# A change to a kernel

A Trainium2 kernel in raw Bass. Each change is traced through the code before it is run; then its result is given, and at the end why.

## The inputs

From the reference program:

~~~python
D_MODEL = 1024
BATCH = 1
SEQ = 512
DEPTH = 1
CHUNK = 64
Q_BLOCK = 128
N_HEADS = 8
HEAD_DIM = 64
ATTN_WIDTH = N_HEADS * 2 * HEAD_DIM
POOL_WINDOWS = (2, 4, 8, 16)
POOL_GROUP = 128
N_POOL_GROUPS = len(POOL_WINDOWS)
POOL_WIDTH = N_POOL_GROUPS * POOL_GROUP
IN_WIDTH = 3 * ATTN_WIDTH + POOL_WIDTH
N_BRANCHES = 2
N_BUCKETS = 32
MAX_DISTANCE = 128
MEM_LEN = 256
X_HEADS = 4
X_HEAD_DIM = D_MODEL // X_HEADS
N_EXPERTS = 32
TOP_K = 4
D_FF = D_MODEL
SWIGLU_ALPHA = 1.702
SWIGLU_LIMIT = 7.0
MOE_BLOCK = 128
EPS = 1e-6
kernel_name = "hybrid_diffattn_pool_moe_chunk_causal"
_drawn_inputs = setup_inputs
def setup_inputs(seed: int = 0) -> dict:
    key = jax.random.key(seed)
    ks = iter(jax.random.split(key, 40))
    L = DEPTH
    f32 = jnp.float32
    def nrm(shape, scale):
        return jax.random.normal(next(ks), shape, f32) * scale
    def gain(shape):
        return 1.0 + nrm(shape, 0.05)
    return {
        "x": nrm((BATCH, SEQ, D_MODEL), 1.0),
        "mem": nrm((BATCH, MEM_LEN, D_MODEL), 1.0),
        "norm_mix_g": gain((L, D_MODEL)),
        "w_in": nrm((L, D_MODEL, IN_WIDTH), D_MODEL ** -0.5),
        "lambda_q1": nrm((L, HEAD_DIM), 0.1),
        "lambda_k1": nrm((L, HEAD_DIM), 0.1),
        "lambda_q2": nrm((L, HEAD_DIM), 0.1),
        "lambda_k2": nrm((L, HEAD_DIM), 0.1),
        "rel_bias": nrm((N_BUCKETS, N_HEADS), 0.5),
        "subln_g": gain((L, 2 * HEAD_DIM)),
        "w_attn_up": nrm((L, ATTN_WIDTH, D_MODEL), ATTN_WIDTH ** -0.5),
        "pool_mix": nrm((L, N_POOL_GROUPS, POOL_GROUP, POOL_GROUP), POOL_GROUP ** -0.5),
        "pool_scale": 1.0 + nrm((L, POOL_WIDTH), 0.1),
        "w_pool_up": nrm((L, POOL_WIDTH, D_MODEL), POOL_WIDTH ** -0.5),
        "w_gate": nrm((L, D_MODEL, N_BRANCHES * D_MODEL), D_MODEL ** -0.5),
        "b_gate": nrm((L, N_BRANCHES * D_MODEL), 0.1),
        "w_out": nrm((L, D_MODEL, D_MODEL), D_MODEL ** -0.5),
        "norm_x_g": gain((L, D_MODEL)),
        "norm_mem_g": gain((L, D_MODEL)),
        "w_xq": nrm((L, D_MODEL, D_MODEL), D_MODEL ** -0.5),
        "w_xkv": nrm((L, D_MODEL, 2 * D_MODEL), D_MODEL ** -0.5),
        "w_xo": nrm((L, D_MODEL, D_MODEL), D_MODEL ** -0.5),
        "norm_ffn_g": gain((L, D_MODEL)),
        "w_router": nrm((L, D_MODEL, N_EXPERTS), D_MODEL ** -0.5),
        "b_router": nrm((L, N_EXPERTS), 0.01),
        "w_gu": nrm((L, N_EXPERTS, D_MODEL, 2 * D_FF), D_MODEL ** -0.5),
        "b_gu": nrm((L, N_EXPERTS, 2 * D_FF), 0.01),
        "w_down": nrm((L, N_EXPERTS, D_FF, D_MODEL), D_FF ** -0.5),
        "b_down": nrm((L, N_EXPERTS, D_MODEL), 0.01),
        "final_norm_g": gain((D_MODEL,)),
    }
def setup_inputs(seed=0):
    import zlib
    import numpy as np
    out = dict(_drawn_inputs(seed))
    spreads = {}
    factors = {'norm_x_g': 4.396, 'b_gu': 8.0, 'b_down': 8.0}
    for name, (base, spread) in spreads.items():
        noise = np.random.default_rng([zlib.crc32(name.encode()), seed]).standard_normal(out[name].shape)
        drawn = base * np.exp(spread * noise) if base else spread * noise
        out[name] = __import__('jax').numpy.asarray(drawn.astype(out[name].dtype))
    for name, factor in factors.items():
        out[name] = (out[name] * factor).astype(out[name].dtype)
    return out
~~~

## The kernel

This version passes the check below. Parts that the changes do not touch are left out, as marked.

~~~python
import math
from contextlib import ExitStack
import concourse.bass as bass
from concourse import mybir
from concourse.alu_op_type import AluOpType as ALU
F32 = mybir.dt.float32
F32R = mybir.dt.float32r
BF16 = mybir.dt.bfloat16
I32 = mybir.dt.int32
U32 = mybir.dt.uint32
ACT = mybir.ActivationFunctionType
AX = mybir.AxisListType
P = 128
D = 1024
KT = D // P
T = 512
TT = T // P
# ... lines 18 to 20 left out
PAD = 16
# ... lines 22 to 24 left out
E = 32
TOPK = 4
CAP = 96
EXTRA = T * TOPK // CAP
BLOCKS = E + EXTRA + 1
# ... lines 30 to 35 left out
RING = 4
# ... lines 37 to 64 left out
CHUNKS, DENSE_UNITS = plan_chunks()
# ... lines 66 to 84 left out
    at = 0
# ... lines 86 to 90 left out
def build(nc, A, out):
    with ExitStack() as ctx:
        def at(name, kb, shape, dt=F32):
            return nc.alloc_sbuf_tensor_at(name, shape, dt, offset=SB0 + int(kb * KB))
# ... lines 95 to 103 left out
        def sem(name):
            return ctx.enter_context(nc.semaphore(name))
# ... lines 106 to 129 left out
        X = at("X", 160, [P, TT, D])
# ... lines 131 to 145 left out
        zeros = at("zeros", 200, [P, D])
        junk_mem = at("junk_mem", 200, [P, D])
        junk_x = at("junk_x", 200, [P, D])
        qxT = at("qxT", 176, [P, KT, T])
        pT = at("pT", 192, [P, 2, 2, T])
# ... lines 151 to 161 left out
        sig = at("sig", 112, [CAP, D])
        lin = at("lin", 116, [CAP, D])
        hid = at("hid", 120, [CAP, D])
# ... lines 165 to 171 stand in the diff
        ones = small("ones", [P, P], BF16)
        lower = small("lower", [P, P], BF16)
        vecT = small("vecT", [P, 53])
# ... lines 175 to 189 left out
            late[0] += (size + 31) // 32 * 32
            return nc.alloc_sbuf_tensor_at(name, shape, dt, offset=SB0 + here)
        sel_gu = at("sel_gu", 182, [3 * E, CAP], BF16)
# ... lines 193 to 203 stand in the diff
        top8 = later("top8", [P, TT, 8])
        topi = later("topi", [P, TT, 8], U32)
        topif = later("topif", [P, TT, TOPK])
        hot = later("hot", [P, TT, TOPK, E])
# ... lines 208 to 212 left out
        base = later("base", [P, E])
        chosenb = later("chosenb", [P, TT, E], BF16)
        nth = later("nth", [P, TT, E])
        logitT = at("logitT", 202, [E, T])
        assert late[0] <= 204 * KB
        late[0] = 192 * KB
        picked = later("picked", [P, TT, TOPK, E])
        destf = later("destf", [P, TT * TOPK])
# ... lines 221 to 227 stand in the diff
        iota_s = at("iota_s", 150, [P, CAP])
        first_sel = at("first_sel", 140, [P, 2, TT, CAP])
        brt = at("brt", 149, [P, E])
        esum = at("esum", 149.25, [P, 2, TT])
        biasrep = at("biasrep", 152, [P, HEADS, RELW])
        vecs = at("vecs", 144, [53, P])
        lamrow = at("lamrow", 145, [P, 4, HD])
        lamjunk = at("lamjunk", 146.5, [P, 2, HD])
        relrow = at("relrow", 147, [P, E, HEADS])
# ... lines 237 to 245 stand in the diff
        act_emptied, dve_emptied = sem("act_emptied"), sem("dve_emptied")
        x_in = [sem(f"x_in{t}") for t in range(TT)]
        vecs_in, lam_in, rel_in, first_in, poolw_in, mem_in, x_again, wr_in = (
            sem(n) for n in ("vecs_in", "lam_in", "rel_in", "first_in", "poolw_in", "mem_in", "x_again", "wr_in"))
        gains_in, braw_in = sem("gains_in"), sem("braw_in")
        const_step, const_ready = sem("const_step"), sem("const_ready")
        chain = sem("chain")
        vec_ps, vec_ready = sem("vec_ps"), sem("vec_ready")
        sq_done, norm_ready, turned, turn_hi, turn_lo = (
            sem(n) for n in ("sq_done", "norm_ready", "turned", "turn_hi", "turn_lo"))
        lam_dots, lam_exp = sem("lam_dots"), sem("lam_exp")
        biasrep_ready, biasrep_out = sem("biasrep_ready"), sem("biasrep_out")
        bias_in, bias_masked = sem("bias_in"), sem("bias_masked")
        pool_ready, pool_ps, mix_ready, mix_hi, mix_lo = (
            sem(n) for n in ("pool_ready", "pool_ps", "mix_ready", "mix_hi", "mix_lo"))
        logits_ps, z_ready, neg_ready, exp_ready, w_ready, wT_ps, wT_ready, av_ps, av_read, asq_ready = (
            sem(n) for n in ("logits_ps", "z_ready", "neg_ready", "exp_ready", "w_ready", "wT_ps", "wT_ready",
                             "av_ps", "av_read", "asq_ready"))
        a_normed, aT_ps, aT_hi, aT_lo = (sem(n) for n in ("a_normed", "aT_ps", "aT_hi", "aT_lo"))
        merged_f, merged_h, merged_l = sem("merged_f"), sem("merged_h"), sem("merged_l")
        xl_ps, xneg, xexp, xp_ready, xpT_ps, xpT_ready, xo_ps, xo_hi, xo_lo = (
            sem(n) for n in ("xl_ps", "xneg", "xexp", "xp_ready", "xpT_ps", "xpT_ready", "xo_ps", "xo_hi", "xo_lo"))
        bias3_ready, hf_ready, hf_stored, hfT_ps, hfT_ready = (
            sem(n) for n in ("bias3_ready", "hf_ready", "hf_stored", "hfT_ps", "hfT_ready"))
        rl_ps, top_sub, top_exp, chosen_ready, rank_ps, count_ps, dest_ready, ctl_ready = (
            sem(n) for n in ("rl_ps", "top_sub", "top_exp", "chosen_ready", "rank_ps", "count_ps", "dest_ready",
                             "ctl_ready"))
        table_zeroed, table_filled, table_in = sem("table_zeroed"), sem("table_filled"), sem("table_in")
        late_const = sem("late_const")
        out_first, xo_first = sem("out_first"), sem("xo_first")
        rlT_ps, rlT_ready = sem("rlT_ps"), sem("rlT_ready")
        first_sel_ready, first_ps, first_ready = sem("first_sel_ready"), sem("first_ps"), sem("first_ready")
        zeros_ready = sem("zeros_ready")
        idx_copied, gathered, x_turned, x_hi, x_ready = (
            sem(n) for n in ("idx_copied", "gathered", "x_turned", "x_hi", "x_ready"))
        sel_gu_ready, sel_dn_ready, gu_biased, dn_biased = (
            sem(n) for n in ("sel_gu_ready", "sel_dn_ready", "gu_biased", "dn_biased"))
# ... lines 283 to 289 stand in the diff
        NORM_X, NORM_MEM, NORM_HX, NORM_FFN, NORM_OUT = range(5)
        SQ_BEFORE = {NORM_X: 0, NORM_MEM: TT, NORM_HX: TT + 2, NORM_FFN: 2 * TT + 2}
        W = {"q": (A["w_in"][0], 0), "k": (A["w_in"][0], D), "v": (A["w_in"][0], 2 * D), "u": (A["w_in"][0], 3 * D),
# ... lines 293 to 296 left out
        MAIN, TAIL = DENSE_UNITS - 4, DENSE_UNITS
# ... lines 298 to 304 left out
        def _(sp):
            for t in range(TT):
                sp.dma_start(x_raw[:, t, :], A["x"][0, t * P:(t + 1) * P, :]).then_inc(x_in[t], 16)
            sp.wait_ge(vecs_in, 16 * len(VEC_ROWS))
            def dense_unit(u):
                ch, half = UNITS[u]
                w, col = W[ch.name]
                if u >= RING:
                    sp.wait_ge(lo_done, u - RING + 1)
                src = w[half * 512:half * 512 + 512, col + ch.c * 512:col + ch.c * 512 + 512]
                dst = raw[:, u % RING, :].rearrange("p (k n) -> p k n", k=4)
                sp.dma_start(dst, src.rearrange("(k p) n -> p k n", p=P)).then_inc(raw_landed[u % RING], 16)
            for u in range(DENSE_UNITS):
                dense_unit(u)
            def gate_up_unit(e, k, m, lo_value=None):
                src = A["w_gu"][0][bass.ds(e, 1), k * P:(k + 1) * P, :].rearrange("a p n -> p (a n)")
                if lo_value is not None:
                    sp.wait_ge(lo_done, lo_value)
                sp.dma_start(raws[m % RAWS], src).then_inc(raw_landed[m % RAWS], 16)
            def down_unit(e, j, m, lo_value):
                src = A["w_down"][0][bass.ds(e, 1), 2 * j * P:(2 * j + 2) * P, :].rearrange(
                    "a (k p) n -> p (a k) n", p=P)
                sp.wait_ge(lo_done, lo_value)
# ... lines 328 to 331 left out
            sp.wait_ge(bias3_ready, 1)
# ... lines 333 to 336 left out
            with sp.Fori(1, E) as i:
                for k in range(KT):
                    gate_up_unit(i, k, k + 8, 12 * i + MAIN + k - RAWS + 1)
                for j in range(4):
                    down_unit(i - 1, j, j + 16, 12 * i + MAIN + 8 + j - RAWS + 1)
            for j in range(4):
                down_unit(E - 1, j, j + 8, 12 * E + MAIN + j - RAWS + 1)
            sp.wait_ge(ctl_ready, 1)
            n_over = sp.value_load(ctl[0:1, EXTRA:EXTRA + 1], min_val=0, max_val=EXTRA)
            with sp.If(n_over > 0):
                with sp.Fori(0, n_over) as n:
                    e = sp.value_load(ctl[0:1, bass.ds(n, 1)], min_val=0, max_val=E - 1)
                    for k in range(KT):
# ... lines 350 to 355 stand in the diff
            sp.wait_ge(out_stored, 16 * TT)
        @block.gpsimd
        def _(pool):
            g = nc.gpsimd
            g.memset(ones[:, :], 1.0).then_inc(const_step, 1)
            g.memset(ident[:, :], 0.0).then_inc(const_step, 1)
            pool.wait_ge(const_step, 2)
            g.affine_select(out=ident[:, :], in_=ident[:, :], compare_op=ALU.not_equal, fill=1.0, base=0,
                            pattern=[[-1, P]], channel_multiplier=1).then_inc(const_ready, 1)
            g.affine_select(out=lower[:, :], in_=ones[:, :], compare_op=ALU.is_gt, fill=0.0, base=0,
                            pattern=[[1, P]], channel_multiplier=-1).then_inc(const_ready, 1)
            pool.dma_start(relrow[:, :, :].rearrange("p b h -> p (b h)"), A["rel_bias"].rearrange(
                "(a b) h -> a (b h)", a=1).broadcast_to([P, E * HEADS])).then_inc(rel_in, 16)
            for n, name in enumerate(("lambda_q1", "lambda_k1", "lambda_q2", "lambda_k2")):
                pool.dma_start(lamrow[:, n, :], A[name][0:1, :].broadcast_to([P, HD])).then_inc(lam_in, 16)
            pool.dma_start(first16[:, :, :].rearrange("p g t -> p (g t)"), A["first_means"].broadcast_to([P, 4 * PAD])
# ... lines 372 to 382 left out
            for h in range(HEADS):
                if h >= 2:
                    pool.wait_ge(z_ready, 2 * TT * (h - 1))
                src = bass.AP(tensor=bias_rows.tensor, offset=h * P * RELW + P - 1, ap=[[RELW - 1, P], [1, T]])
                pool.dma_start(relbias[:, h % 2, :], src).then_inc(bias_in, 16)
                pool.wait_ge(bias_in, 16 * (h + 1))
                g.memset(relbias[0:CHUNK, h % 2, T - CHUNK:T], NEG).then_inc(bias_masked, 1)
            pool.wait_ge(av_ps, STEPS)
            g.memset(zeros[:, :], 0.0).then_inc(zeros_ready, 1)
# ... lines 392 to 396 left out
            pool.dma_start(X[:, :, :], A["x"][0].rearrange("(t p) d -> p t d", p=P)).then_inc(x_again, 16)
# ... lines 398 to 401 left out
            pool.wait_ge(xo_ps, 2 * XH)
            pool.dma_start(gain_ffn[:, :], A["norm_ffn_g"][0:1, :].broadcast_to([P, D])).then_inc(gains_in, 16)
            pool.dma_start(gain_out[:, :], A["final_norm_g"].rearrange("(a d) -> a d", a=1).broadcast_to([P, D])
# ... lines 405 to 418 stand in the diff
                   allow_small_or_imprecise_dtypes=True).then_inc(late_const, 1)
            g.memset(pick[:, :], 1.0).then_inc(const_step, 1)
            for n in range(3):
                pool.wait_ge(const_step, 4 + n)
# ... lines 423 to 433 stand in the diff
                                     in_offset=bass.IndirectOffsetOnAxis(ap=idx_cur[:, :], axis=0)
                                     ).then_inc(gathered, 16)
            def select(sel, e, ready, biased=None, used=None):
                pool.wait_ge(const_step, 7)
# ... lines 438 to 443 stand in the diff
                                     in_offset=bass.IndirectOffsetOnAxis(ap=first_idx[:, e:e + 1], axis=0)
                                     ).then_inc(gathered, 16)
            select(sel_gu, 0, sel_gu_ready)
            select(sel_dn, 0, sel_dn_ready)
            pool.wait_ge(hf_stored, 16 * TT)
            gather_first(0)
            pool.wait_ge(x_turned, 1)
# ... lines 451 to 470 stand in the diff
                with pool.Fori(E, n_over + E) as n:
                    e = pool.value_load(ctl[0:1, bass.ds(n - E, 1)], min_val=0, max_val=E - 1)
# ... lines 473 to 485 stand in the diff
            prepared = [0]
            def prep(u):
                act.wait_ge(raw_landed[u % RING], landed(u))
                if u >= RING:
                    act.wait_ge(unit_used, u - RING + 1)
                s.activation(whi[:, u % RING, :], raw[:, u % RING, :], ACT.Copy).then_inc(hi_done, 1)
# ... lines 492 to 500 left out
            def turn_evac(turn, base, hi, gcol):
                for k in range(KT):
                    act.wait_ge(turned, KT * turn + k + 1)
                    s.activation(hi[:, k, :], ps[:, (base + k) % 8, :], ACT.Copy, scale=vecT[:, gcol + k:gcol + k + 1]
                                 ).then_inc(turn_hi, 1)
            def read_chunk(ch, tile, last=4, extra=None, held_back=0):
# ... lines 507 to 509 left out
                for i in range(last):
                    ins = tile(i, ps[:, ch.bank + i, :])
                ins.then_inc(act_emptied, 1)
# ... lines 513 to 537 left out
            for it in range(STEPS + 4):
# ... lines 539 to 546 left out
                if 0 <= st < STEPS:
# ... lines 548 to 551 left out
                    s.activation(wtsT[:, st % 2, 0:kb, :], ps[:, 4 + st % 2, 0:kb * P].rearrange(
                        "p (k q) -> p k q", k=kb), ACT.Copy).then_inc(wT_ready, 1)
# ... lines 554 to 559 left out
                    s.activation(asq[:, :], qa[:, h, qt * P:(qt + 1) * P], ACT.Square,
                                 accum_out=ssa[:, TT * h + qt:TT * h + qt + 1]).then_inc(asq_ready, 1)
            for h in range(HEADS):
# ... lines 563 to 570 stand in the diff
            bg = vec_column("b_gate")
            for ch in OF["g0"]:
                read_chunk(ch, lambda i, b: s.activation(
                    branch[:, 4 * ch.c + i, :], b, ACT.Sigmoid, bias=vecT[:, bg + 4 * ch.c + i:bg + 4 * ch.c + i + 1]))
            for ch in OF["ya"]:
# ... lines 576 to 582 stand in the diff
                    gate1[:, 4 * ch.c + i, :], b, ACT.Sigmoid,
                    bias=vecT[:, bg + 8 + 4 * ch.c + i:bg + 8 + 4 * ch.c + i + 1]))
            gate1_evac(OF["g1"][0])
            mg = vec_column("norm_mem_g")
            for k in range(KT):
                act.wait_ge(turned, KT + k // 2 * 2 + 2)
                s.activation(mThi[:, k, :], ps[:, OF["mt"][0].bank + k // 2, k % 2 * MEM:(k % 2 + 1) * MEM], ACT.Copy,
                             scale=vecT[:, mg + k:mg + k + 1]).then_inc(turn_hi, 1)
# ... lines 591 to 594 left out
            for k in range(KT):
                act.wait_ge(merged_f, k + 1)
                s.activation(mergedhi[:, k, :], branch[:, k, :], ACT.Copy).then_inc(merged_h, 1)
            for ch in OF["xk"]:
                read_chunk(ch, lambda i, b: s.activation(kxT[:, 4 * ch.c + i, :], b[:, 0:MEM], ACT.Copy),
# ... lines 600 to 612 left out
            def cross_out(h):
                for j in range(2):
                    act.wait_ge(xo_ps, 2 * h + j + 1)
                    s.activation(oThi[:, 2 * h + j, :], ps[:, 4 + j, :], ACT.Copy).then_inc(xo_hi, 1)
            for it in range(XH * TT + 1):
# ... lines 618 to 622 left out
                if 0 <= st < XH * TT:
# ... lines 624 to 627 left out
                    s.activation(pT[:, h % 2, :, qt * P:(qt + 1) * P], ps[:, 2 + st % 2, 0:MEM].rearrange(
                        "p (k q) -> p k q", k=2), ACT.Copy).then_inc(xpT_ready, 1)
# ... lines 630 to 639 left out
            for t in range(TT):
                act.wait_ge(hf_ready, t + 1)
                act.dma_start(hf_rows[t * P:(t + 1) * P, :], hf_tile[t]).then_inc(hf_stored, 16)
            for k in range(KT):
                act.wait_ge(hfT_ps, k + 1)
                s.activation(hfT[:, k, :], ps[:, (OF["xo"][0].bank + k) % 8, :], ACT.Copy).then_inc(hfT_ready, 1)
            act.wait_ge(rlT_ps, 1)
            s.activation(logitT[:, :], ps[0:E, OF["xo"][0].bank, :], ACT.Copy).then_inc(rlT_ready, 1)
            prep_to(DENSE_UNITS + RING)
            act.wait_ge(top_sub, 1)
            s.activation(gatew[:, :], gatew[:, :], ACT.Exp).then_inc(top_exp, 1)
            def hi(m, raw_value, used_value):
                act.wait_ge(raw_landed[m % RAWS], raw_value)
                act.wait_ge(unit_used, used_value)
                s.activation(whi[:, m % RING, :], raws[m % RAWS], ACT.Copy).then_inc(hi_done, 1)
            def gate(i1):
                act.wait_ge(glu_ready, i1)
                s.activation(sig[:, :], glu[:, :], ACT.Sigmoid, scale=ALPHA).then_inc(sig_ready, 1)
            def x_part(i1):
                act.wait_ge(x_turned, i1)
                s.activation(xhi[:, :, :], ps[:, 6:8, :].rearrange("p b (k n) -> p (b k) n", n=P)[:, :, 0:CAP], ACT.Copy
                             ).then_inc(x_hi, 1)
            def a_part(i1):
# ... lines 663 to 675 stand in the diff
                if j == 11:
                    gate(1)
                    x_part(2)
                hi(j, moe_landed(j), U + j - RING + 1)
            def block(i, last=False):
                for j in range(4, 12):
                    if j == 7:
                        a_part(i + 0)
                    hi(j + 8, 32 * i + (moe_landed(j + 8) - 32), 12 * i + (MAIN + j - RING + 1))
                gate(i + 1)
                x_part(i + 2)
                for j in range(12, 16):
# ... lines 688 to 699 stand in the diff
                with act.Fori(0, n_over) as n:
                    for j in range(8):
                        hi(j, 32 * n + moe_landed(12 * E + j), 12 * n + (TAIL + 12 * E + j - RING + 1))
                    gate(n + (E + 1))
                    x_part(n + (E + 2))
# ... lines 705 to 713 stand in the diff
                    act.wait_ge(sq_done, 3 * TT + 2 + t)
                s.activation(junk_out[:, :], X[:, t, :], ACT.Square, accum_out=stat[:, NORM_OUT, t:t + 1]
                             ).then_inc(sq_done, 1)
        @block.vector
        def _(dve):
# ... lines 719 to 721 left out
            def link(ins):
                links[0] += 1
                ins.then_inc(chain, 1)
                dve.wait_ge(chain, links[0])
# ... lines 726 to 742 left out
            def norm(which, tiles, dst, src):
                dve.wait_ge(sq_done, SQ_BEFORE[which] + tiles[-1] + 1)
                rstd(stat[:, which, tiles[0]:tiles[-1] + 1], D)
                for t in tiles:
                    v_.tensor_scalar(dst(t), src(t), stat[:, which, t:t + 1], None, ALU.mult).then_inc(norm_ready, 1)
# ... lines 748 to 756 left out
            v_.tensor_scalar(gsub, vecT[:, sub:sub + 1], 1.0 - LAM_INIT, None, ALU.mult).then_inc(vec_ready, 1)
# ... lines 758 to 763 left out
            for n in range(2):
                ins = v_.tensor_tensor_reduce(lamjunk[:, n, :], lamrow[:, 2 * n, :], lamrow[:, 2 * n + 1, :], 1.0, 0.0,
                                              ALU.mult, ALU.add, lam4[:, n:n + 1])
            ins.then_inc(lam_dots, 1)
# ... lines 768 to 770 left out
            for i in range(3):
                ins = v_.memset(padded[i][:, 0:PAD], 0.0)
# ... lines 773 to 777 left out
            for g, w in enumerate(WINDOWS):
                cur, spare = 0, [1, 2]
                ins = v_.tensor_copy(padded[0][:, PAD:], ps[:, ch.bank + g, :])
                if g == len(WINDOWS) - 1:
                    ins.then_inc(dve_emptied, 1)
# ... lines 783 to 801 left out
            for g in range(4):
                dve.wait_ge(pool_ps, g + 1)
                v_.tensor_scalar(mixT[:, g, :], ps[:, OF["pm"][0].bank + g, :], vecT[:, pcol + g:pcol + g + 1], None,
                                 ALU.mult).then_inc(mix_ready, 1)
            dve.wait_ge(mix_ready, 4)
            v_.memset(newton[:, 0, 0:1], 0.0).then_inc(dve_emptied, 1)
            for it in range(STEPS + 3):
                if it < STEPS:
# ... lines 810 to 813 left out
                    for m in range(2):
                        v_.tensor_tensor_reduce(zexp[:, b, m, 0:n], ps[:, 2 * b + m, 0:n], relbias[:, h % 2, T - n:T],
                                                1.0, -3e38, ALU.add, ALU.max, att[:, b, m:m + 1]).then_inc(z_ready, 1)
                    dve.wait_ge(z_ready, 2 * it + 2)
                    v_.tensor_scalar(att[:, b, 2:4], att[:, b, 0:2], -1.0, None, ALU.mult).then_inc(neg_ready, 1)
                st = it - 1
                if 0 <= st < STEPS:
# ... lines 821 to 827 left out
                    v_.scalar_tensor_tensor(out=wts[:, b, 0:n], in0=zexp[:, b, 0, 0:n], scalar=att[:, b, 6:7],
                                            in1=zexp[:, b, 1, 0:n], op0=ALU.mult, op1=ALU.add).then_inc(w_ready, 1)
# ... lines 830 to 837 left out
            for h in range(HEADS):
                o = qa[:, h, :].rearrange("p (q d) -> p q d", q=TT)
                v_.tensor_tensor(o, o, ssa[:, h * TT:(h + 1) * TT].unsqueeze(2).broadcast_to([P, TT, P]),
                                 ALU.mult).then_inc(a_normed, 1)
# ... lines 842 to 851 left out
            for ch in OF["ya"]:
                dve.wait_ge(act_emptied, OF["g0"][ch.c].emptied)
                dve.wait_ge(unit_used, ch.end_unit)
                for i in range(4):
                    c = branch[:, 4 * ch.c + i, :]
                    ins = v_.tensor_tensor(c, ps[:, ch.bank + i, :], c, ALU.mult)
                ins.then_inc(dve_emptied, 1)
# ... lines 859 to 863 left out
            for k in range(KT):
                dve.wait_ge(turn_hi, KT + k // 2 * 2 + 2)
                ins = v_.scalar_tensor_tensor(
                    out=mTlo[:, k, :], in0=ps[:, OF["mt"][0].bank + k // 2, k % 2 * MEM:(k % 2 + 1) * MEM],
                    scalar=vecT[:, mg + k:mg + k + 1], in1=mThi[:, k, :].bitcast(F32), op0=ALU.mult, op1=ALU.subtract)
            ins.then_inc(dve_emptied, 1)
            prep_to(OF["g1"][-1].end_unit + RING)
            for ch in OF["yb"]:
                dve.wait_ge(act_emptied, OF["g1"][ch.c].emptied)
                dve.wait_ge(unit_used, ch.end_unit)
                for i in range(4):
                    c = gate1[:, 4 * ch.c + i, :]
                    ins = v_.tensor_tensor(c, ps[:, ch.bank + i, :], c, ALU.mult)
                ins.then_inc(dve_emptied, 1)
                dve.wait_ge(dve_emptied, ch.emptied)
                prep_to(ch.end_unit + RING)
                for i in range(4):
                    k = 4 * ch.c + i
                    v_.tensor_tensor(branch[:, k, :], branch[:, k, :], gate1[:, k, :], ALU.add).then_inc(merged_f, 1)
# ... lines 883 to 888 left out
            def residual(half, ch, first_done, count):
# ... lines 890 to 893 left out
                for i in range(2):
                    x = X[:, 2 * half + i, :]
                    ins = v_.tensor_tensor(x, ps[:, ch.bank + 2 * i:ch.bank + 2 * i + 2, :].rearrange(
                        "p b n -> p (b n)"), x, ALU.add)
                ins.then_inc(dve_emptied, 1)
# ... lines 899 to 910 left out
            for it in range(XH * TT + 1):
# ... lines 912 to 916 left out
                if 0 <= st < XH * TT:
                    dve.wait_ge(xexp, st + 1)
                    link(v_.reciprocal(xst[:, st % 4, 2:3], xst[:, st % 4, 1:2]))
                    v_.tensor_scalar(ex[:, st % 4, :], ex[:, st % 4, :], xst[:, st % 4, 2:3], None,
                                     ALU.mult).then_inc(xp_ready, 1)
# ... lines 922 to 934 left out
            for half in range(2):
# ... lines 936 to 938 left out
                for t in (2 * half, 2 * half + 1):
                    v_.scalar_tensor_tensor(out=hf_tile[t], in0=X[:, t, :], scalar=stat[:, NORM_FFN, t:t + 1],
                                            in1=gain_ffn[:, :], op0=ALU.mult, op1=ALU.mult).then_inc(hf_ready, 1)
# ... lines 942 to 948 left out
            def x_part(i1):
                dve.wait_ge(x_hi, i1)
                v_.tensor_tensor(xlo[:, :, :], ps[:, 6:8, :].rearrange("p b (k n) -> p (b k) n", n=P)[:, :, 0:CAP],
                                 xhi[:, :, :].bitcast(F32), ALU.subtract).then_inc(x_ready, 1)
            def a_part(i1):
                dve.wait_ge(a_hi, i1)
                v_.tensor_tensor(alo[:, :, :], ps[:, 6:8, :].rearrange("p b (k n) -> p (b k) n", n=P)[:, :, 0:CAP],
                                 ahi[:, :, :].bitcast(F32), ALU.subtract).then_inc(a_ready, 1)
            def gate(i1, used_value):
                dve.wait_ge(unit_used, used_value)
# ... lines 959 to 962 left out
                dve.wait_ge(glu_ready, i1)
                dve.wait_ge(gu_read, i1)
                v_.scalar_tensor_tensor(out=lin[:, :], in0=lin[:, :], scalar=1.0, in1=glu[:, :], op0=ALU.add,
                                        op1=ALU.mult).then_inc(t_ready, 1)
                dve.wait_ge(t_ready, i1)
                dve.wait_ge(sig_ready, i1)
                v_.tensor_tensor(hid[:, :], lin[:, :], sig[:, :], ALU.mult).then_inc(hid_ready, 1)
            dve.wait_ge(rl_ps, 1)
            link(v_.tensor_tensor(logit[:, :, :], ps[:, OF["xo"][0].bank + 1, 0:TT * E].rearrange("p (t e) -> p t e", t=TT),
                                  brt[:, :].unsqueeze(1).broadcast_to([P, TT, E]), ALU.add))
            for t in range(TT):
                ins = v_.max(top8[:, t, :], logit[:, t, :])
            link(ins)
            for t in range(TT):
                ins = v_.max_index(topi[:, t, :], top8[:, t, :], logit[:, t, :])
            link(ins)
            gw = gatew[:, :].rearrange("p (t k) -> p t k", t=TT)
# ... lines 980 to 986 stand in the diff
                                      [P, TT * TOPK, E]), ALU.is_equal))
            link(v_.tensor_reduce(chosen[:, :, :], hot[:, :, :, :].rearrange("p t k e -> p t e k"), AX.X, ALU.add
                                  ))
# ... lines 990 to 993 left out
            for e in range(2):
                for t in range(TT):
                    v_.tensor_scalar(first_sel[:, e, t, :], iota_s[:, :], rank[:, t, e:e + 1], chosen[:, t, e:e + 1],
                                     ALU.is_equal, ALU.mult).then_inc(first_sel_ready, 1)
# ... lines 998 to 1004 left out
            own = base
# ... lines 1006 to 1021 left out
            for j in range(3, (T - 1) // CAP + 1):
                link(v_.scalar_tensor_tensor(out=nth[:, :, :], in0=rank[:, :, :], scalar=float(j * CAP),
                                             in1=nth[:, :, :], op0=ALU.is_ge, op1=ALU.add))
            link(v_.tensor_tensor(nth[:, :, :], nth[:, :, :], over[:, :, :], ALU.add))
            link(v_.tensor_tensor(over[:, :, :], over[:, :, :], base[:, :].unsqueeze(1).broadcast_to([P, TT, E]),
                                  ALU.mult))
            link(v_.tensor_tensor(over[:, :, :], over[:, :, :], iota_e[:, :].unsqueeze(1).broadcast_to([P, TT, E]),
                                  ALU.add))
            link(v_.scalar_tensor_tensor(out=over[:, :, :], in0=nth[:, :, :], scalar=float(1 - CAP * BLOCKS),
                                         in1=over[:, :, :], op0=ALU.mult, op1=ALU.add))
            link(v_.scalar_tensor_tensor(out=rank[:, :, :], in0=rank[:, :, :], scalar=float(BLOCKS),
                                         in1=over[:, :, :], op0=ALU.mult, op1=ALU.add))
            for t in range(TT):
                ins = v_.tensor_tensor(picked[:, t, :, :], hot[:, t, :, :],
                                       rank[:, t, :].unsqueeze(1).broadcast_to([P, TOPK, E]), ALU.mult)
            link(ins)
            link(v_.tensor_reduce(destf[:, :], picked[:, :, :, :].rearrange("p t k e -> p (t k) e"), AX.X, ALU.add))
            v_.tensor_copy(dest[:, :], destf[:, :]).then_inc(dest_ready, 1)
# ... lines 1040 to 1046 stand in the diff
            link(v_.tensor_scalar(ctlf[:, 0:EXTRA], ctlf[:, 0:EXTRA], float(E - 1), None, ALU.min))
            link(v_.tensor_copy(ctlf[:, EXTRA:EXTRA + 1], upto[:, 16 + E - 1:16 + E]))
            v_.tensor_copy(ctl[0:1, :], ctlf[0:1, :]).then_inc(ctl_ready, 1)
# ... lines 1050 to 1055 left out
            def block(i, last=False):
                for j in range(4, 12):
                    if j == 7:
                        a_part(i + 0)
                    lo(j + 8, 12 * i + (MAIN + j + 1))
                gate(i + 1, 12 * i + (MAIN + 8))
                x_part(i + 2)
                for j in range(12, 16):
                    if last and j == 13:
                        a_part(i + 1)
                    lo(j + 8, 12 * i + (MAIN + j + 1))
            with dve.Fori(1, E - 1) as i:
# ... lines 1068 to 1070 left out
            with dve.If(n_over > 0):
                with dve.Fori(0, n_over) as n:
                    for j in range(8):
                        lo(j, 12 * n + (TAIL + 12 * E + j + 1))
                    gate(n + (E + 1), 12 * n + (TAIL + 12 * E + 8))
                    x_part(n + (E + 2))
                    for j in range(8, 12):
# ... lines 1078 to 1091 stand in the diff
                for tt in (t, t + 1):
                    v_.scalar_tensor_tensor(out=fin[:, tt, :], in0=X[:, tt, :],
                                            scalar=stat[:, NORM_OUT, tt:tt + 1], in1=gain_out[:, :],
                                            op0=ALU.mult, op1=ALU.mult).then_inc(fin_ready, 1)
        @block.tensor
        def _(pe):
            t_ = nc.tensor
            def split_product(dst, first, second, start, stop):
                t_.matmul(dst, first[0], second[0], start=start, stop=False)
                t_.matmul(dst, first[0], second[1], start=False, stop=False)
                return t_.matmul(dst, first[1], second[0], start=False, stop=stop)
# ... lines 1103 to 1106 left out
            def dense(ch, act_hi, act_lo, feature_major, ready=None, n=T, tiles=4):
                free_banks(ch)
                kts = 4 * ch.units
                for half in range(ch.units):
                    u = ch.first_unit + half
                    if ready:
                        pe.wait_ge(ready[0], ready[1][half])
                    pe.wait_ge(lo_done, u + 1)
                    for kk in range(4):
                        k = 4 * half + kk
                        for i in range(tiles):
                            if feature_major:
# ... lines 1119 to 1121 left out
                                dst = ps[:, ch.bank + i, 0:n]
                            else:
# ... lines 1124 to 1126 left out
                                dst = ps[:, ch.bank + i, :]
# ... lines 1128 to 1149 left out
            def turn(base, src, ready, before, done, second=None):
                for pair in range(2):
                    for k0 in (0, KT // 2):
                        if pair == 0 and k0 and second is not None:
                            pe.wait_ge(*second)
                        for t in (2 * pair, 2 * pair + 1):
                            pe.wait_ge(ready, before + t + 1)
# ... lines 1157 to 1163 left out
            t_.transpose(ps[:, 6, 0:53], vecs[:, :], ident[0:53, 0:53]).then_inc(vec_ps, 1)
# ... lines 1165 to 1312 left out
            def turn_x(i1, free=None):
                pe.wait_ge(gathered, 16 * i1)
# ... lines 1315 to 1320 left out
            def turn_a(i1, free):
                pe.wait_ge(hid_ready, i1)
# ... lines 1323 to 1327 left out
            def gate_up(i1, first_lo, free=None, halfway=None):
                pe.wait_ge(sel_gu_ready, i1)
# ... lines 1330 to 1333 left out
                mm.then_inc(gu_biased, 1)
                pe.wait_ge(x_ready, i1)
# ... lines 1336 to 1345 left out
            def down(i1, first_lo, free=None):
                pe.wait_ge(sel_dn_ready, i1)
                if free is not None:
                    pe.wait_ge(y_copied, free)
# ... lines 1350 to 1352 left out
                mm.then_inc(dn_biased, 1)
                pe.wait_ge(a_ready, i1)
# ... lines 1355 to 1402 left out
~~~

## The check

Each version is built for the chip and then run in the instruction-level simulator with its race detector on. The run must end, and the outputs must be finite and agree with the reference within bounds. A version can fail by a data race, a semaphore race, a deadlock, NaN or inf, wrong values, a read of memory that it has not written, or a refusal by the build. The simulator fills memory that was never written with NaN and refuses most reads of bytes that still belong to an earlier tile.

## Change 1, to the kernel above

~~~diff
--- before.py
+++ after.py
@@ -165,7 +165,8 @@
         ahi = at("ahi", 124, [P, KT, CAP], F32R)
         alo = at("alo", 136, [P, KT, CAP], F32R)
         ybuf = at("ybuf", 140, [CAP, D])
-        parts = at("parts", 0, [P, TT * TOPK, D])
+        added = at("added", 0, [P, TT, D])
+        mark = at("mark", 183.0625, [1, 1])
         junk_out = at("junk_out", 96, [P, D])
         fin = at("fin", 112, [P, TT, D])
         ident = small("ident", [P, P])
@@ -193,11 +194,14 @@
         sel_dn = at("sel_dn", 182.25, [3 * E, CAP], BF16)
         pick = at("pick", 182.5, [96, E], BF16)
         idx_cur = at("idx_cur", 182.75, [CAP, 1], I32)
-        slots = at("slots", 183, [CAP, BLOCKS], I32)
+        ycur = at("ycur", 183, [CAP, 2], I32)
+        ygate = at("ygate", 183, [CAP, 2])
+        slots = at("slots", 192, [CAP, BLOCKS, 2], I32)
         dest = at("dest", 183.25, [P, TT * TOPK], I32)
         gatew = at("gatew", 183.375, [P, TT * TOPK])
         ctl = at("ctl", 183.5, [1, EXTRA + 1], I32)
-        tok = at("tok", 183.625, [P, TT], I32)
+        entry = at("entry", 183.875, [P, TT * TOPK, 2], I32)
+        entry_gate = at("entry_gate", 183.875, [P, TT * TOPK, 2])
         tokf = at("tokf", 183.6875, [P, TT])
         first_idx = at("first_idx", 183.75, [CAP, 2], I32)
         logit = later("logit", [P, TT, E])
@@ -221,7 +225,7 @@
         assert late[0] <= 196 * KB
         tail_le = at("tail_le", 144, [P, EXTRA, E])
         ctlf = at("ctlf", 146.75, [P, EXTRA + 1])
-        zero_rows = at("zero_rows", 147.75, [BLOCKS, CAP], I32)
+        empty = at("empty", 150.5, [CAP, BLOCKS, 2], I32)
         iota_e = at("iota_e", 148.25, [P, E])
         over_base = at("over_base", 148.5, [P, E])
         iota_j = at("iota_j", 148.75, [P, EXTRA])
@@ -237,9 +241,9 @@
         first16 = at("first16", 198.5, [P, 4, PAD])
         poolw = at("poolw", 200, [P, 4, P])
         ps = ctx.enter_context(nc.psum_tensor("ps", [P, 8, 512], F32))
-        hf_rows = nc.dram_tensor("hf_rows", [T, D], F32, kind="Internal").ap()
-        slot_table = nc.dram_tensor("slot_table", [CAP * BLOCKS, 1], I32, kind="Internal").ap()
-        y_rows = nc.dram_tensor("y_rows", [CAP * BLOCKS, D], F32, kind="Internal").ap()
+        hf_rows = nc.dram_tensor("hf_rows", [T + CAP, D], F32, kind="Internal").ap()
+        slot_table = nc.dram_tensor("slot_table", [CAP * BLOCKS, 2], I32, kind="Internal").ap()
+        moe_rows = nc.dram_tensor("moe_rows", [T + CAP, D], F32, kind="Internal").ap()
         bias_rows = nc.dram_tensor("bias_rows", [HEADS, P, RELW], F32, kind="Internal").ap()
         raw_landed = [sem(f"raw_landed{i}") for i in range(RAWS)]
         hi_done, lo_done, unit_used = sem("hi_done"), sem("lo_done"), sem("unit_used")
@@ -283,7 +287,8 @@
         glu_ready, gu_read, sig_ready, t_ready, hid_ready, a_turned, a_hi, a_ready = (
             sem(n) for n in ("glu_ready", "gu_read", "sig_ready", "t_ready", "hid_ready", "a_turned",
                              "a_hi", "a_ready"))
-        y_copied, y_stored, moe_done = sem("y_copied"), sem("y_stored"), sem("moe_done")
+        rows_zeroed, ycur_ready, gate_ready = sem("rows_zeroed"), sem("ycur_ready"), sem("gate_ready")
+        y_copied, y_added, moe_done = sem("y_copied"), sem("y_added"), sem("moe_done")
         part_in = [sem(f"part_in{t}") for t in range(TT)]
         fin_sq, fin_ready, out_stored = sem("fin_sq"), sem("fin_ready"), sem("out_stored")
         block = ctx.enter_context(nc.Block())
@@ -350,6 +355,9 @@
                         gate_up_unit(e, k, k, 12 * n + (TAIL + 12 * E + k - RAWS + 1))
                     for j in range(4):
                         down_unit(e, j, j + 8, 12 * n + (TAIL + 12 * E + 8 + j - RAWS + 1))
+            sp.wait_ge(moe_done, 1)
+            for t in range(TT):
+                sp.dma_start(added[:, t, :], moe_rows[t * P:(t + 1) * P, :]).then_inc(part_in[t], 16)
             for t in range(TT):
                 sp.wait_ge(fin_ready, t + 1)
                 sp.dma_start(out[0, t * P:(t + 1) * P, :], fin[:, t, :]).then_inc(out_stored, 16)
@@ -405,14 +413,17 @@
                            ).then_inc(gains_in, 16)
             pool.wait_ge(bias3_ready, 1)
             pool.dma_start(brt[:, :], A["b_router"][0:1, :].broadcast_to([P, E])).then_inc(gains_in, 16)
-            g.memset(zero_rows[:, :], 0).then_inc(const_step, 1)
+            g.memset(mark[:, :], 0.0)
+            g.memset(empty[:, :, 1], 0).then_inc(const_step, 1)
+            g.iota(empty[:, :, 0], [[0, BLOCKS]], base=T, channel_multiplier=1).then_inc(late_const, 1)
             g.iota(iota_e[:, :], [[1, E]], base=0, channel_multiplier=0,
                    allow_small_or_imprecise_dtypes=True).then_inc(late_const, 1)
             g.iota(over_base[:, :], [[-1, E]], base=E - 1, channel_multiplier=0,
                    allow_small_or_imprecise_dtypes=True).then_inc(late_const, 1)
             g.iota(iota_j[:, :], [[1, EXTRA]], base=0, channel_multiplier=0,
                    allow_small_or_imprecise_dtypes=True).then_inc(late_const, 1)
-            g.iota(tok[:, :], [[P, TT]], base=0, channel_multiplier=1).then_inc(late_const, 1)
+            g.iota(entry[:, :, 0].rearrange("p (t k) -> p t k", t=TT), [[P, TT], [0, TOPK]], base=0, channel_multiplier=1
+                   ).then_inc(late_const, 1)
             g.iota(tokf[:, :], [[P, TT]], base=0, channel_multiplier=1,
                    allow_small_or_imprecise_dtypes=True).then_inc(late_const, 1)
             g.iota(iota_s[:, :], [[1, CAP]], base=0, channel_multiplier=0,
@@ -423,11 +434,14 @@
                 g.affine_select(out=pick[E * n:E * n + E, :], in_=pick[E * n:E * n + E, :], compare_op=ALU.is_equal,
                                 fill=0.0, base=0, pattern=[[-1, E]], channel_multiplier=1).then_inc(const_step, 1)
             pool.wait_ge(const_step, 7)
-            pool.dma_start(slot_table.rearrange("(b s) a -> b (s a)", s=CAP), zero_rows[:, :]).then_inc(table_zeroed, 16)
+            pool.wait_ge(late_const, 7)
+            pool.dma_start(slot_table.rearrange("(s b) a -> s (b a)", b=BLOCKS), empty[:, :, :].rearrange("s b a -> s (b a)")
+                           ).then_inc(table_zeroed, 16)
             def gather(block_column, copied, turned_before):
                 pool.wait_ge(table_in, 16)
                 pool.wait_ge(x_turned, turned_before)
-                g.tensor_copy(idx_cur[:, :], slots[:, bass.ds(block_column, 1)]).then_inc(idx_copied, 1)
+                g.tensor_copy(idx_cur[:, :], slots[:, bass.ds(block_column, 1), 0]).then_inc(idx_copied, 1)
+                pool.wait_ge(rows_zeroed, 16 * (TT + 2))
                 pool.wait_ge(hf_stored, 16 * TT)
                 pool.wait_ge(idx_copied, copied)
                 g.indirect_dma_start(out=xg[:, :], out_offset=None, in_=hf_rows,
@@ -438,6 +452,17 @@
                 if used is not None:
                     pool.wait_ge(biased, used)
                 g.tensor_copy(sel[:, :], pick[:, bass.ds(e, 1)].broadcast_to([3 * E, CAP])).then_inc(ready, 1)
+            def add_rows(block_column, ready, before=None):
+                if before is not None:
+                    pool.wait_ge(y_added, before)
+                g.tensor_copy(ycur[:, :], slots[:, bass.ds(block_column, 1), :].rearrange("s b a -> s (b a)")
+                              ).then_inc(ycur_ready, 1)
+                pool.wait_ge(rows_zeroed, 16 * (TT + 2))
+                pool.wait_ge(y_copied, ready)
+                pool.wait_ge(ycur_ready, ready)
+                g.tensor_tensor(mark[:, :], ident[0:1, 0:1], ident[0:1, 1:2], ALU.add)
+                g.indirect_dma_start(out=moe_rows, out_offset=bass.IndirectOffsetOnAxis(ap=ycur[:, 0:1], axis=0),
+                                     in_=ybuf[:, :], in_offset=None, compute_op=ALU.add).then_inc(y_added, 16)
             def gather_first(e):
                 pool.wait_ge(first_ready, e + 1)
                 g.indirect_dma_start(out=xg[:, :], out_offset=None, in_=hf_rows,
@@ -451,20 +476,28 @@
             gather_first(1)
             select(sel_gu, 1, sel_gu_ready, gu_biased, 1)
             pool.wait_ge(table_zeroed, 16)
-            pool.wait_ge(late_const, 6)
             pool.wait_ge(dest_ready, 1)
+            pool.wait_ge(gate_ready, 1)
             for n in range(TT * TOPK):
                 g.indirect_dma_start(
                     out=slot_table, out_offset=bass.IndirectOffsetOnAxis(ap=dest[:, n:n + 1], axis=0),
-                    in_=tok[:, n // TOPK:n // TOPK + 1], in_offset=None).then_inc(table_filled, 16)
+                    in_=entry[:, n, :], in_offset=None).then_inc(table_filled, 16)
             pool.wait_ge(table_filled, 16 * TT * TOPK)
-            pool.dma_start(slots[:, :], slot_table.rearrange("(s b) a -> s (b a)", b=BLOCKS)).then_inc(table_in, 16)
+            pool.dma_start(slots[:, :, :].rearrange("s b a -> s (b a)"), slot_table.rearrange("(s b) a -> s (b a)", b=BLOCKS)
+                           ).then_inc(table_in, 16)
             gather(2, 1, 2)
             select(sel_dn, 1, sel_dn_ready, dn_biased, 1)
-            with pool.Fori(2, E) as i:
+            select(sel_gu, 2, sel_gu_ready, gu_biased, 2)
+            gather(3, 2, 3)
+            add_rows(0, 1)
+            select(sel_dn, 2, sel_dn_ready, dn_biased, 2)
+            with pool.Fori(3, E) as i:
                 select(sel_gu, i, sel_gu_ready, gu_biased, i + 0)
                 gather(i + 1, i, i + 1)
+                add_rows(i - 2, i - 1, 16 * i - 32)
                 select(sel_dn, i, sel_dn_ready, dn_biased, i + 0)
+            add_rows(E - 2, E - 1, 16 * (E - 2))
+            add_rows(E - 1, E, 16 * (E - 1))
             pool.wait_ge(ctl_ready, 1)
             n_over = pool.value_load(ctl[0:1, EXTRA:EXTRA + 1], min_val=0, max_val=EXTRA)
             with pool.If(n_over > 0):
@@ -473,13 +506,10 @@
                     select(sel_gu, e, sel_gu_ready, gu_biased, n + 0)
                     select(sel_dn, e, sel_dn_ready, dn_biased, n + 0)
                     gather(n + 1, n, n + 1)
-            pool.wait_ge(moe_done, 1)
-            for t in range(TT):
-                for k in range(TOPK):
-                    n = t * TOPK + k
-                    g.indirect_dma_start(out=parts[:, n, :], out_offset=None, in_=y_rows,
-                                         in_offset=bass.IndirectOffsetOnAxis(ap=dest[:, n:n + 1], axis=0)
-                                         ).then_inc(part_in[t], 16)
+                    add_rows(n, n + 1, 16 * n)
+                    pool.wait_ge(y_added, 16 * n + 16)
+            pool.wait_ge(y_added, 16 * E)
+            g.memset(mark[:, :], 0.0).then_inc(moe_done, 1)
         @block.scalar
         def _(act):
             s = nc.scalar
@@ -563,8 +593,10 @@
                 act.wait_ge(aT_ps, h + 1)
                 s.activation(aThi[:, h, :], ps[:, (OF["g0"][0].bank + h) % 8, :], ACT.Copy, scale=gsub).then_inc(aT_hi, 1)
             act.wait_ge(zeros_ready, 1)
-            act.dma_start(y_rows.rearrange("(s b) d -> s b d", b=BLOCKS)[:, E:, :],
-                          zeros[0:CAP, :].unsqueeze(1).broadcast_to([CAP, BLOCKS - E, D])).then_inc(y_stored, 16)
+            for t in range(TT):
+                act.dma_start(moe_rows[t * P:(t + 1) * P, :], zeros[:, :]).then_inc(rows_zeroed, 16)
+            act.dma_start(moe_rows[T:, :], zeros[0:CAP, :]).then_inc(rows_zeroed, 16)
+            act.dma_start(hf_rows[T:, :], zeros[0:CAP, :]).then_inc(rows_zeroed, 16)
             for i in range(4):
                 s.activation(mixhi[:, i, :], mixT[:, i, :], ACT.Copy).then_inc(mix_hi, 1)
             prep_to(OF["v"][-1].end_unit + RING)
@@ -576,7 +608,7 @@
                 act.wait_ge(dve_emptied, ch.emptied)
                 prep_to(ch.end_unit + RING)
             act.wait_ge(mem_in, 16 * (MEM // P))
-            act.wait_ge(y_stored, 16)
+            act.wait_ge(rows_zeroed, 16 * (TT + 2))
             squares(NORM_MEM, range(MEM // P), lambda t: mem_raw[:, t, :], junk_mem[:, :])
             def gate1_evac(ch):
                 read_chunk(ch, lambda i, b: s.activation(
@@ -663,13 +695,11 @@
                 act.wait_ge(a_turned, i1)
                 s.activation(ahi[:, :, :], ps[:, 6:8, :].rearrange("p b (k n) -> p (b k) n", n=P)[:, :, 0:CAP], ACT.Copy
                              ).then_inc(a_hi, 1)
-            def store(i0, i1, used_value, stored_value):
-                act.wait_ge(y_stored, stored_value)
+            def weigh(i1, used_value):
+                act.wait_ge(ycur_ready, i1)
                 act.wait_ge(unit_used, used_value)
-                s.activation(ybuf[:, :], ps[0:CAP, 4:6, :].rearrange("p b n -> p (b n)"), ACT.Copy).then_inc(y_copied, 1)
-                dst = y_rows.rearrange("(s b) d -> s b d", b=BLOCKS)[:, bass.ds(i0, 1), :].rearrange("s a d -> s (a d)")
-                act.wait_ge(y_copied, i1)
-                act.dma_start(dst, ybuf[:, :]).then_inc(y_stored, 16)
+                s.activation(ybuf[:, :], ps[0:CAP, 4:6, :].rearrange("p b n -> p (b n)"), ACT.Copy, scale=ygate[:, 1:2]
+                             ).then_inc(y_copied, 1)
             U = DENSE_UNITS
             x_part(1)
             for j in range(4, 12):
@@ -688,12 +718,11 @@
                     if last and j == 13:
                         a_part(i + 1)
                     hi(j + 8, 32 * i + (moe_landed(j + 8) - 32), 12 * i + (MAIN + j - RING + 1))
-                store(i - 1, i + 0, 12 * i + (MAIN + 12), 16 * i)
+                weigh(i + 0, 12 * i + (MAIN + 12))
             with act.Fori(1, E - 1) as i:
                 block(i)
             block(E - 1, last=True)
-            store(E - 1, E, 12 * E + MAIN + 4, 16 * E)
-            act.wait_ge(y_stored, 16 * (E + 1))
+            weigh(E, 12 * E + MAIN + 4)
             act.wait_ge(ctl_ready, 1)
             n_over = act.value_load(ctl[0:1, EXTRA:EXTRA + 1], min_val=0, max_val=EXTRA)
             with act.If(n_over > 0):
@@ -705,9 +734,7 @@
                     for j in range(8, 12):
                         hi(j, 32 * n + moe_landed(12 * E + j), 12 * n + (TAIL + 12 * E + j - RING + 1))
                     a_part(n + (E + 1))
-                    store(n + E, n + (E + 1), 12 * n + (TAIL + 12 * E + 12), 16 * n + 16 * (E + 1))
-                    act.wait_ge(y_stored, 16 * n + 16 * (E + 2))
-            s.activation(junk_out[:, 0:1], ones[:, 0:1], ACT.Copy).then_inc(moe_done, 1)
+                    weigh(n + (E + 1), 12 * n + (TAIL + 12 * E + 12))
             for t in range(TT):
                 act.wait_ge(fin_sq, t + 1)
                 if t > 0:
@@ -980,7 +1007,7 @@
             v_.tensor_tensor(gw, top8[:, :, 0:TOPK], top8[:, :, 0:1].broadcast_to([P, TT, TOPK]),
                              ALU.subtract).then_inc(top_sub, 1)
             link(v_.tensor_copy(topif[:, :, :], topi[:, :, 0:TOPK]))
-            dve.wait_ge(late_const, 6)
+            dve.wait_ge(late_const, 7)
             link(v_.tensor_tensor(hot[:, :, :, :].rearrange("p t k e -> p (t k) e"),
                                   iota_e[:, :].unsqueeze(1).broadcast_to([P, TT * TOPK, E]),
                                   topif[:, :, :].rearrange("p t k -> p (t k)").unsqueeze(2).broadcast_to(
@@ -1040,7 +1067,8 @@
             dve.wait_ge(top_exp, 1)
             link(v_.tensor_reduce(esum[:, 0, :], gw, AX.X, ALU.add))
             link(v_.reciprocal(esum[:, 1, :], esum[:, 0, :]))
-            link(v_.tensor_tensor(gw, gw, esum[:, 1, :].unsqueeze(2).broadcast_to([P, TT, TOPK]), ALU.mult))
+            v_.tensor_tensor(entry_gate[:, :, 1].rearrange("p (t k) -> p t k", t=TT), gw,
+                             esum[:, 1, :].unsqueeze(2).broadcast_to([P, TT, TOPK]), ALU.mult).then_inc(gate_ready, 1)
             link(v_.tensor_tensor(tail_le[:, :, :], upto[:, 16:].unsqueeze(1).broadcast_to([P, EXTRA, E]),
                                   iota_j[:, :].unsqueeze(2).broadcast_to([P, EXTRA, E]), ALU.is_le))
             link(v_.tensor_reduce(ctlf[:, 0:EXTRA], tail_le[:, :, :], AX.X, ALU.add))
@@ -1078,14 +1106,8 @@
                         lo(j, 12 * n + (TAIL + 12 * E + j + 1))
                     a_part(n + (E + 1))
             for t in range(TT):
-                dve.wait_ge(part_in[t], 16 * TOPK)
-                for k in range(TOPK):
-                    n = t * TOPK + k
-                    ins = v_.scalar_tensor_tensor(out=X[:, t, :], in0=parts[:, n, :], scalar=gatew[:, n:n + 1],
-                                                  in1=X[:, t, :], op0=ALU.mult, op1=ALU.add)
-                    if k < TOPK - 1:
-                        link(ins)
-                ins.then_inc(fin_sq, 1)
+                dve.wait_ge(part_in[t], 16)
+                v_.tensor_tensor(X[:, t, :], X[:, t, :], added[:, t, :], ALU.add).then_inc(fin_sq, 1)
             for t in range(0, TT, 2):
                 dve.wait_ge(sq_done, 3 * TT + 2 + t + 2)
                 rstd(stat[:, NORM_OUT, t:t + 2], D)
~~~

### Trace

1. The diff, in order.
- `added` [P,4,1024] at 0 replaces `parts`; `mark` [1,1] at 183.0625.
- `ycur`/`ygate` share 183; `slots` [96,54,2] moves to 192; `tok` becomes `entry`/`entry_gate` at 183.875.
- `empty` at 150.5 replaces `zero_rows`.
- `hf_rows` gains CAP rows; `slot_table` becomes two wide; `moe_rows` replaces `y_rows`.
- Semaphores `rows_zeroed`, `ycur_ready`, `gate_ready`, `y_added` arrive; `y_stored` goes.
- SP loads `added` after `moe_done`.
- Pool builds `empty` and `entry`, gathers, calls `add_rows`, peels trip i=2, and raises `moe_done`.
- ACT zeroes DRAM rows; `store` becomes `weigh`.
- DVE waits `late_const` 7, writes `entry_gate`, and does one add per token tile.

2. Small tiles, in bytes from 183 KB. `ycur` 0–8, `mark` 64–68, `dest` 256–320, `gatew` 384–448, `ctl` 512–600 (22 words), `tokf` 704–720, `first_idx` 768–776, `entry` 896–1024 (16·2·4). Nothing overlaps. `entry` ends exactly at 184 KB.

3. `empty` is 54·2·4 = 432 bytes, 150.5 to 150.92. `iota_s` ends at 150.375 and `biasrep` starts at 152. Pool writes `empty` behind the same `bias3_ready` wait as `iota_s` beside it.

4. `slots`, 432 bytes at 192, lies in `picked` (2048 bytes from 192). Can its DMA land while `picked` is live? The reduce into `destf` is linked, and `dest_ready` comes from the following copy. Pool waits for `dest_ready`, then for all scatters, before loading `slots`. `pT` at 192 is cross-attention data, finished before `picked` is written. The second `later` region holds only `picked` and `destf`. Whether an unprinted MoE tile covers 192 is not shown.

5. Counters. `const_step`: ones, ident, `empty[:, :, 1]`, `pick` make 4; three selects make 7. `late_const`: `empty`, `iota_e`, `over_base`, `iota_j`, `entry`, `tokf`, `iota_s` make 7. Both engines wait for 7. Pool's wait comes before the table DMA, so both columns of `empty` are complete.

6. Table values. `empty[s,b,0] = 512 + s`, gate 0. `dest` is slot·54 + block, matching `"(s b) a -> s (b a)"`. `entry[:, :, 0]` is p + 128t for all four k, and column n = 4t + k matches `dest[:, n:n + 1]`. DVE's strided write fills column 1, `gate_ready` orders it, and pool waits before the scatters. DVE and pool write disjoint bytes. The scatter moves [P,2] rows into a [5184,2] table.

7. Do the gate's bits survive `g.tensor_copy(ycur...)` as int32? For GpSimd, the Trainium skill says the ordinary elementwise path computes in fp32. If the copy does too, a pattern near 1.05e9 rounds at 64, so it moves by at most 32 units. That is 32 float ulps of the gate, a relative error of a few 1e-6. Zero stays zero and `512 + s` is exact. The result is tolerable either way.

8. `ygate` and `ycur` are two handles on the same bytes, and so are `entry` and `entry_gate`. These are fixed-address allocations, not pool tiles with releases. The bytes are written before each read: `act.wait_ge(ycur_ready, i1)` covers `ygate`, and pool's `late_const` and `gate_ready` waits cover `entry`.

9. Zeroing. `rows_zeroed` receives 4 + 1 + 1 DMAs, 96 = 16·(TT+2), and every wait asks for the full total. ACT waits before overwriting `zeros` through `junk_mem` at the same 200. `gather_first` has no such wait on the new rows of `hf_rows`. However, ACT has waited by the time it issues the `hf_stored` DMAs, and pool waits for those.

10. Accumulation. Repeated destination indices in one accumulating DMA would lose addends, as the Trainium skill's DMA page states. Within one block the tokens differ, and an empty slot s has its own row 512 + s, so indices are unique. Across blocks, accumulates to one row must not overlap in flight. `add_rows(0, 1)` has no predecessor; trip i=3 waits 16; i=31 waits 464 = 16·29; then 480 and 496. Each value equals all earlier adds, so at most one is in flight. In the overflow, n=32 waits 512, then 528.

11. Reuse of `ybuf` and `ycur`. `weigh(i1)` needs `ycur_ready` i1, raised only after the previous `y_added`, so the old DMA has read `ybuf`. `ycur` is rewritten after that DMA too, and the previous `weigh` finished through `y_copied`. Blocks 0 and 1 gather token 0 into unfilled slots under `first_idx`, but their table gate is 0 and their row is a spare, so they contribute nothing.

12. Does the peeled order deadlock? Units run gate/up 0, gate/up 1, down 0. `weigh(1)` waits 12+MAIN+12 = DENSE_UNITS+20 = 8+8+4 units. Before `add_rows(0, 1)` pool needs `gu_biased` 2 and `x_turned` 3; ACT itself takes `x_part(3)` before `weigh(1)`. Afterwards `sel_dn` 2 waits `dn_biased` 2, while down 1 already has its selector. Gate/up of block 2 has its selector from the peeled `select(sel_gu, 2, ...)`. At i=3, `gather(4)` needs `x_turned` 4, for which gather(3) is issued; `add_rows(1, 2, 16)` then serves `weigh(2)`.

13. End of the loop. At i=31 pool gathers block 32, then `sel_dn` 31 after `dn_biased` 31, then adds 30 and 31. Down 31 has that selector and `y_copied` 31 from `weigh(31)`. In an overflow trip n=32, `gather(33)` copies with `idx_copied` 32: two peeled plus 29 loop copies plus this one. It waits `x_turned` 33, already given in `block(31)`. ACT's `x_part(34)` is fed before `weigh(33)`. Column n+1 is at most 53 of 54.

14. `mark` is written by a memset, by adds and by the last memset, all pool work on partition 0, and nobody reads it. The core that owns partition 0 takes its share in sequence. `ident` was complete long before, known through `av_ps`. One-element SBUF operands are legal for pool.

15. Tail. `moe_done` follows the last `y_added`, which follows `y_copied` and thus the final matmuls and the raw reads behind them. ACT's and DVE's last `x_part` precede their last weight units. SP may therefore overwrite 0–16 KB and read `moe_rows`. Each `part_in[t]` gets one DMA, 16, which DVE waits for. The removed `y_stored` waits in `store` and the tail guarded `y_rows` and `ybuf`; `y_added` takes both roles. ACT's junk writes at 96 follow `fin_sq`, hence `moe_done`.

16. Forecast: no fault found. The riskiest new access is the read-modify-write of `moe_rows`, closed by `pool.wait_ge(y_added, before)` and the spare rows 512 + s. What remains open is an unprinted tile over `slots` and acceptance of the aliased handles. The change is expected to pass.

Verdict before the run: it passes the check (chance of passing: 77 in 100).

### Result

The version read memory that it had not written, or went out of bounds.

~~~text
RuntimeError: Attempt to read data for sbuf tensor entry_139 (id: 96) accessed memory that's potentially conflicting with
  - entry_gate_140 (line 94, 
~~~

## Trying a fix

The message refuses a read through `entry` (id 96), because its bytes potentially conflict with `entry_gate`; it is cut in that tensor's "line 94". Change 1 put both names at 183.875. Pool's iota writes column 0 through `entry`, DVE later writes column 1 through `entry_gate`, and the scatter reads `entry[:, n, :]`, both columns. The waits on `late_const` and `gate_ready` order this correctly, but the simulator keeps ownership per tensor, so the gate words belong to the other tensor. Step 8 held the aliasing harmless; step 16 left its acceptance open. `ycur` and `ygate` at 183 repeat the slip: pool writes one and `weigh` reads the other. A repair needs one tensor for each place, viewed as F32 with `bitcast`, as `xhi` already is. Separate places would not put the gate beside its token.

~~~diff
--- before.py
+++ after.py
@@ -196,5 +196,4 @@
         idx_cur = at("idx_cur", 182.75, [CAP, 1], I32)
         ycur = at("ycur", 183, [CAP, 2], I32)
-        ygate = at("ygate", 183, [CAP, 2])
         slots = at("slots", 192, [CAP, BLOCKS, 2], I32)
         dest = at("dest", 183.25, [P, TT * TOPK], I32)
@@ -202,5 +201,4 @@
         ctl = at("ctl", 183.5, [1, EXTRA + 1], I32)
         entry = at("entry", 183.875, [P, TT * TOPK, 2], I32)
-        entry_gate = at("entry_gate", 183.875, [P, TT * TOPK, 2])
         tokf = at("tokf", 183.6875, [P, TT])
         first_idx = at("first_idx", 183.75, [CAP, 2], I32)
@@ -699,5 +697,6 @@
                 act.wait_ge(ycur_ready, i1)
                 act.wait_ge(unit_used, used_value)
-                s.activation(ybuf[:, :], ps[0:CAP, 4:6, :].rearrange("p b n -> p (b n)"), ACT.Copy, scale=ygate[:, 1:2]
+                s.activation(ybuf[:, :], ps[0:CAP, 4:6, :].rearrange("p b n -> p (b n)"), ACT.Copy,
+                             scale=ycur[:, :].bitcast(F32)[:, 1:2]
                              ).then_inc(y_copied, 1)
             U = DENSE_UNITS
@@ -1068,5 +1067,5 @@
             link(v_.tensor_reduce(esum[:, 0, :], gw, AX.X, ALU.add))
             link(v_.reciprocal(esum[:, 1, :], esum[:, 0, :]))
-            v_.tensor_tensor(entry_gate[:, :, 1].rearrange("p (t k) -> p t k", t=TT), gw,
+            v_.tensor_tensor(entry[:, :, :].bitcast(F32)[:, :, 1].rearrange("p (t k) -> p t k", t=TT), gw,
                              esum[:, 1, :].unsqueeze(2).broadcast_to([P, TT, TOPK]), ALU.mult).then_inc(gate_ready, 1)
             link(v_.tensor_tensor(tail_le[:, :, :], upto[:, 16:].unsqueeze(1).broadcast_to([P, EXTRA, E]),
~~~

Every write and read of the two places now goes through `entry` or `ycur`, so no second tensor owns the gate words. The F32 views keep the same 4-byte size, addresses and steps, and no wait or count changes. The new risk is small: slicing after `bitcast`. A fault hidden behind the first weighs more: `slots` at 192 against an unprinted tile, the unsynchronised `mark` instructions, or the gate's bits in the int32 copy. Chance of passing: 77 in 100.

The patched version failed with a data race.

~~~text
RaceCondition: Single-core race (core 0)
WRITE(mark_114) without proper synchronization with prior op WRITE(mark_114) which is Pool instruction #332, but this WRITE is only synchronized with Pool instructions through #331.
Prior Instruction I-849 :  PL TensorTensor wait:S[ycur_ready]>=32 out=[dt.float32@mark_114_set:[[1, 1], [1, 1]]] in=[dt.float32@ident_117_set:[[128, 1], [1, 1]], dt.float32@ident_117_set+1:[[128, 1], [1, 1]]] op=AluOpType.add 
Current Instruction I-939 :  PL Memset wait:S[y_added]>=512 out=[dt.float32@mark_114_set:[[1, 1], [1, 1]]] mode=Const constant=0  update:S[moe_done]++1
Prior Instruction Traceback:
  File 
~~~

### A second try, on top of the first

The first fault is gone: the refused read of `entry` no longer occurs, and a race that it hid now shows. Prior instruction I-849, Pool #332, is the `g.tensor_tensor(mark[:, :], ...)` of the last unconditional `add_rows`, behind `ycur_ready` 32. Current instruction I-939 is the memset of `mark` that raises `moe_done`. It waits for `y_added` 512, yet is synchronized only through Pool #331. The add carries no increment, and the wait at 512 counts the scatters' completions, not the add's. Earlier adds are covered, since the next `ycur` copy increments `ycur_ready` and is waited for; after the last add no such copy follows. Step 14 took shared partition 0 as enough. The memset only has to signal, so it needs a word of its own; a counted add would need another semaphore.

~~~diff
--- before.py
+++ after.py
@@ -167,5 +167,5 @@
         ybuf = at("ybuf", 140, [CAP, D])
         added = at("added", 0, [P, TT, D])
-        mark = at("mark", 183.0625, [1, 1])
+        mark = at("mark", 183.0625, [1, 2])
         junk_out = at("junk_out", 96, [P, D])
         fin = at("fin", 112, [P, TT, D])
@@ -459,5 +459,5 @@
                 pool.wait_ge(y_copied, ready)
                 pool.wait_ge(ycur_ready, ready)
-                g.tensor_tensor(mark[:, :], ident[0:1, 0:1], ident[0:1, 1:2], ALU.add)
+                g.tensor_tensor(mark[:, 0:1], ident[0:1, 0:1], ident[0:1, 1:2], ALU.add)
                 g.indirect_dma_start(out=moe_rows, out_offset=bass.IndirectOffsetOnAxis(ap=ycur[:, 0:1], axis=0),
                                      in_=ybuf[:, :], in_offset=None, compute_op=ALU.add).then_inc(y_added, 16)
@@ -508,5 +508,5 @@
                     pool.wait_ge(y_added, 16 * n + 16)
             pool.wait_ge(y_added, 16 * E)
-            g.memset(mark[:, :], 0.0).then_inc(moe_done, 1)
+            g.memset(mark[:, 1:2], 0.0).then_inc(moe_done, 1)
         @block.scalar
         def _(act):
~~~

The adds now write word 0 and the last memset word 1, so the reported pair shares no bytes. The opening memset of both words is ordered by the counted pool work and waits that follow it. `mark` takes bytes 64 to 72, well below `dest` at 256, and `moe_done` still follows the `y_added` waits. What remains is the tail: the load into `added`, its reads of `moe_rows`, and the final values have not been reached yet. Chance of passing: 80 in 100.

The patched version passed the check.

The run confirms that both faults are gone in the simulator; the patched version was not run on a chip. No run tested the `ycur` view alone. The last patch only quiets the check: `mark` is unread, and core 0 makes both writes in order. It gives up no overlap, only one more word. "a counted add would need another semaphore" is false: the add could increment `const_step`, with a wait from 8 upward.

## Why change 1 failed

The check's description gives the first rule, that most reads are refused where the bytes still belong to another tile; order does not change the owner. Before the change `tok` and `slots` each had one name and no gate travelled with them. By the code a chip would read the intended bytes, since `gate_ready` rides on the DVE instruction and orders the write before the scatter. Only the checker objects.

The second rule is the race detector's: a Pool write is ordered before a later Pool write to the same bytes only through an explicit drain, or through an increment, on it or on a later Pool compute instruction, that a wait has counted. A DMA's completion does not count for a compute instruction issued before it that its engine has neither waited for nor drained. Before the change `mark` did not exist, and ACT raised `moe_done` on `junk_out`.

The trace in hindsight. Step 8 went wrong. It says "These are fixed-address allocations, not pool tiles with releases. The bytes are written before each read", and closes on the waits. It assumed, without testing it, that ownership applies to released pool tiles alone. The printed lines were enough: `entry_gate[:, :, 1]` is the only writer of column 1, and `ygate` has no writer under its own name. Step 6 followed the same write and read by address and not by name. Step 16 listed "acceptance of the aliased handles" as open yet still forecast a pass.

Step 14 was wrong for the check as well. Its "The core that owns partition 0 takes its share in sequence" describes the chip, where the two writes fall to one core, but the detector asks for a counted increment or an explicit drain. The add in `add_rows` has no `then_inc`, and after the last one no Pool compute instruction with an increment comes before the closing memset. The patched version gives that memset a word of its own. The counts in step 5 and the waits in step 10 hold.

To carry over. When a change gives one SBUF range two handles to mix dtypes, check for each read that its bytes were last written under that same name. A semaphore between the accesses does not satisfy this check, while a `bitcast` of one handle did here. For an SBUF scratch word written twice by one engine, find the counted increment or the explicit drain between the writes, even if nobody reads the word.
